# A change to a kernel

A Trainium2 kernel in raw Bass for eight cores. Each change is traced through the code before it is run; then its result is given, and at the end why.

## The inputs

From the reference program:

~~~python
D_MODEL = 1024
BATCH = 8
SEQ = 8192
DEPTH = 1
DEC_BATCH = 16
DEC_SEQ = 32
PAST_LEN = 2048
CHUNK = 64
SGU_CHUNK = 128
N_SGU_HEADS = 4
SGU_WIDTH = D_MODEL // 2
SGU_HEAD_DIM = SGU_WIDTH // N_SGU_HEADS
N_CONV_GROUPS = 4
CONV_WIDTH = D_MODEL // 2
CONV_K = 3
MIX_WIDTH = SGU_WIDTH + CONV_WIDTH
IN_PROJ = 2 * SGU_WIDTH + 3 * CONV_WIDTH
N_MEM = 256
N_MEM_HEADS = 4
MEM_HEAD_DIM = D_MODEL // N_MEM_HEADS
D_FF = -(-8 * D_MODEL // (3 * 256)) * 256
ALPHA = (2.0 * DEPTH) ** 0.25
BETA = (8.0 * DEPTH) ** -0.25
LN_EPS = 1e-5
kernel_name = 'hybrid_sgu_shortconv_memxattn_step'
def setup_inputs(seed: int = 0) -> dict:
    key = jax.random.key(seed)
    ks = iter(jax.random.split(key, 40))
    nrm = lambda shape, scale: jax.random.normal(next(ks), shape, jnp.float32) * scale
    gain = lambda shape: 1.0 + nrm(shape, 0.01)
    L = DEPTH
    return {
        'x_prompt': nrm((BATCH, SEQ, D_MODEL), 1.0),
        'x_sample': nrm((DEC_BATCH, DEC_SEQ, D_MODEL), 1.0),
        'cache_mem_k': nrm((L, DEC_BATCH, N_MEM, N_MEM_HEADS, MEM_HEAD_DIM), 1.0),
        'cache_mem_v': nrm((L, DEC_BATCH, N_MEM, N_MEM_HEADS, MEM_HEAD_DIM), BETA),
        'state_conv': nrm((L, DEC_BATCH, CONV_K - 1, CONV_WIDTH), 1.0),
        'mem_prompt': nrm((BATCH, N_MEM, D_MODEL), 1.0),
        'w_in': nrm((L, D_MODEL, IN_PROJ), D_MODEL ** -0.5),
        'sgu_ln_g': gain((L, N_SGU_HEADS, SGU_HEAD_DIM)),
        'sgu_ln_b': nrm((L, N_SGU_HEADS, SGU_HEAD_DIM), 0.01),
        'w_s': nrm((L, N_SGU_HEADS, SGU_CHUNK, SGU_CHUNK), SGU_CHUNK ** -0.5),
        'b_s': gain((L, N_SGU_HEADS, SGU_CHUNK)),
        'w_conv': nrm((L, CONV_K, CONV_WIDTH), CONV_K ** -0.5),
        'w_out': nrm((L, MIX_WIDTH, D_MODEL), BETA * MIX_WIDTH ** -0.5),
        'ln_mix_g': gain((L, D_MODEL)),
        'ln_mix_b': nrm((L, D_MODEL), 0.01),
        'w_q': nrm((L, D_MODEL, D_MODEL), D_MODEL ** -0.5),
        'w_mem_k': nrm((L, D_MODEL, D_MODEL), D_MODEL ** -0.5),
        'w_mem_v': nrm((L, D_MODEL, D_MODEL), BETA * D_MODEL ** -0.5),
        'w_mem_o': nrm((L, D_MODEL, D_MODEL), BETA * D_MODEL ** -0.5),
        'ln_mem_g': gain((L, D_MODEL)),
        'ln_mem_b': nrm((L, D_MODEL), 0.01),
        'w_gate': nrm((L, D_MODEL, D_FF), D_MODEL ** -0.5),
        'w_up': nrm((L, D_MODEL, D_FF), D_MODEL ** -0.5),
        'w_down': nrm((L, D_FF, D_MODEL), BETA * D_FF ** -0.5),
        'ln_ffn_g': gain((L, D_MODEL)),
        'ln_ffn_b': nrm((L, D_MODEL), 0.01),
    }
~~~

## The kernel

This version passes the check below. Parts that the changes do not touch are left out, as marked.

~~~python
import contextlib
import heapq
import numpy as np
import concourse.bass as bass
import concourse.mybir as mybir
from concourse.bass_utils import run_bass_kernel_spmd
F32 = mybir.dt.float32
BF16 = mybir.dt.bfloat16
FP16 = mybir.dt.float16
AF = mybir.ActivationFunctionType
ALU = mybir.AluOpType
D = 1024
DFF = 2816
NF = DFF // 128
# ... lines 15 to 17 left out
TT = 512
# ... lines 19 to 49 left out
    def bitcast(self, *a, **k):
        return View(self.lease, self.steps + (("bitcast", a, k),))
# ... lines 52 to 83 left out
        self.dma = stream is not None
# ... lines 85 to 88 left out
        self.nbytes = nbytes
# ... lines 90 to 95 left out
        self.table = table
        self.leases = []
class Sched:
# ... lines 99 to 107 left out
    def op(self, eng, fn, reads=(), writes=(), dma=None, dur=0.1, nbytes=0, pkt=8, table=None, dprio=0.0):
        o = Op(eng, fn, dma, dur, self.prio + dprio, nbytes, pkt, len(self.ops), table)
        reads, writes = flat(reads), flat(writes)
        deps = []
        for b in reads:
            deps.extend(b.writers)
            if b.excl:
                deps.extend(r for r in b.readers if r.eng != eng)
        for b in writes:
            deps.extend(b.writers)
            deps.extend(b.readers)
        seen = set()
        for d in deps:
            if d is o or id(d) in seen:
                continue
            seen.add(id(d))
            o.deps.append(d)
        for b in reads:
            b.readers.append(o)
        for b in writes:
            if b.readers:
                b.writers = [o]
                b.readers = []
            else:
                b.writers.append(o)
        for b in {id(b): b for b in list(reads) + list(writes)}.values():
            if b.lease is not None:
                b.lease.ops.append(o)
                o.leases.append(b.lease)
        self.ops.append(o)
        return o
# ... lines 139 to 162 left out
    def order(self):
# ... lines 164 to 168 left out
        dma = {"t": 0.0, "v": 0}
        table = None
# ... lines 171 to 237 left out
        while ev:
            t, _, kind, x = heapq.heappop(ev)
            if kind == 2:
# ... lines 241 to 243 left out
            if kind == 0:
                e = x.eng
                heapq.heappush(ready[e], (x.prio, x.seq, x))
            else:
                e = x
                if kind == 1:
# ... lines 250 to 259 left out
            elif e == "tensor":
                skip, o = [], None
                while ready[e]:
                    c = heapq.heappop(ready[e])
                    got = choose(c[2], t)
                    if got is not None:
                        o = c[2]
                        break
# ... lines 268 to 274 left out
            if e == "scalar" and o.table is not None and table is not None and o.table != table:
                same = [c for c in ready[e] if c[2].table in (None, table) and c[0] < o.prio + 0.25]
                if same:
                    c = min(same)
                    ready[e].remove(c)
                    heapq.heapify(ready[e])
# ... lines 281 to 287 stand in the diff
                occ = o.dur
                if e == "scalar" and o.table is not None:
                    if table is not None and o.table != table:
                        occ += 1.4
                    table = o.table
                o.fin = t + occ
# ... lines 294 to 298 left out
            push(t + occ, 1, e)
# ... lines 300 to 305 left out
    def emit(self, final_wait_eng="sync"):
# ... lines 307 to 319 left out
        for e in QUEUES:
            for o in q[e]:
                best = {}
                dmadeps = {}
                for d in o.deps:
                    if d.dma:
                        if d.cnt > dmadeps.get(d.stream, 0):
# ... lines 327 to 342 left out
        with contextlib.ExitStack() as st:
# ... lines 344 to 346 left out
            for e in QUEUES:
# ... lines 348 to 350 left out
                def body(eng, ops=ops, e=e):
# ... lines 352 to 354 left out
                    for o in ops:
                        for pe_, d in o.best.items():
                            if waited.get(pe_, 0) < d.sig:
                                eng.wait_ge(sems[pe_], d.sig)
                                waited[pe_] = d.sig
                        for s, c in o.dmadeps.items():
                            if dwaited.get(s, 0) < c:
# ... lines 362 to 368 left out
                    if e == final_wait_eng:
                        for s, c in total.items():
                            if dwaited.get(s, 0) < c:
                                eng.wait_ge(dsems[s], c)
                getattr(block, e)(body)
A_PIECES = ["in_v"] + ["in_c%d" % m for m in range(4)] + ["out0", "out1"]
B_PIECES = ["gu%d" % j for j in range(NF // 2)] + ["d%d_%d" % (h, k) for h in range(2) for k in range(3)]
# ... lines 376 to 382 stand in the diff
def piece_cols(name):
    return 3072 if name in ("d0_2", "d1_2") else 4096
def build(NT, debug=False):
    nc = bass.Bass("TRN2", target_bir_lowering=False)
    SEQ = NT * TT
    def din(name, shape, dt=F32):
        return nc.dram_tensor(name, shape, dt, kind="ExternalInput").ap()
    def dout(name, shape, dt=F32):
        return nc.dram_tensor(name, shape, dt, kind="ExternalOutput").ap()
# ... lines 392 to 400 left out
    small = din("small", [128, 36])
# ... lines 402 to 408 left out
    mk_o = dout("mem_k_prompt", [256, D])
    mv_o = dout("mem_v_prompt", [256, D])
    cvp_o = dout("conv_prompt", [128, 8])
# ... lines 412 to 420 stand in the diff
        banks = [st.enter_context(nc.psum_tensor("bank%d" % i, [128, 512], F32)) for i in range(8)]
        S = Sched(nc, banks, {"A": range(8), "B": range(8)})
        op = S.op
        B = {}
        def buf(name, excl=False):
            if name not in B:
                B[name] = Buf(name, excl)
            return B[name]
        NRA, NU = 3, 16
        ra = [T("ra%d" % i, [128, 4096], BF16) for i in range(NRA)]
        rb = T("rb", [128, NU * 1024], BF16)
# ... lines 432 to 434 left out
        F2 = T("F2", [128, 8, TT], FP16)
        hT = T("hT", [128, NF, TT], BF16)
        NXB = 3
        xb = [T("xb%d" % i, [128, D], BF16) for i in range(NXB)]
        vh = T("vh", [128, 4, 512], BF16)
# ... lines 440 to 442 left out
        NSG = 4
        sg = [T("sg%d" % i, [128, TT], F32) for i in range(NSG)]
# ... lines 445 to 451 left out
        ident16 = T("ident16", [128, 128], FP16)
        WT = T("WT", [128, 4, 128], BF16)
        WTS = T("WTS", [64, 4, 64], BF16)
        smallT = T("smallT", [128, 36], F32)
        halo_p = T("halo_p", [128, 4, 2], F32)
        mhalf = T("mhalf", [128, 4], F32)
        NST = 11
# ... lines 459 to 461 left out
        rs = [T("rs%d" % i, [128, 4], F32) for i in range(NST)]
        nm = [T("nm%d" % i, [128, 4], F32) for i in range(NST)]
# ... lines 464 to 467 left out
        FS0, FS1 = [early[:, 2560 + i * 512:3072 + i * 512].rearrange("p (k n) -> p k n", k=8) for i in range(2)]
        FS2 = early[:, 2048:2560].bitcast(FP16).rearrange("p (k n) -> p k n", k=8)
        hS = early[:, 3584:4992].rearrange("p (f n) -> p f n", f=NF)
# ... lines 471 to 476 stand in the diff
            return View(le), Buf("bank", True, le)
        def c_mm(n, cols):
            return n * max(0.056, (cols + 6) / 2400.0)
# ... lines 480 to 483 left out
        def V(fn, reads, writes, cols, **k):
            return op("vector", fn, reads, writes, dur=c_v(cols), **k)
        def A(fn, reads, writes, cols, **k):
            return op("scalar", fn, reads, writes, dur=c_a(cols), **k)
        def P(fn, reads, writes, dur, **k):
            return op("gpsimd", fn, reads, writes, dur=dur, **k)
        def MM(items, reads, writes, cols):
            items = list(items)
# ... lines 492 to 497 left out
        def rot(name, n):
            i = ctr.get(name, 0)
            ctr[name] = i + 1
            return i % n
        rctr = {"A": 0, "B": 0}
# ... lines 503 to 513 stand in the diff
            if r == "B":
                us = units(4, 4)
                return us[0], rb[:, us[0] * 1024:us[0] * 1024 + 4096], tuple(buf("ringB%d" % u) for u in us)
            while (r, rctr[r] % NRA) in pinned:
                rctr[r] += 1
            i = rctr[r] % NRA
            rctr[r] += 1
            return i, ra[i], buf("ringA%d" % i)
        def store(name, src, b, stream, nco=4096):
            dst = wsc[sidx[name]]
# ... lines 524 to 540 stand in the diff
                   dma="r%s%d" % (r, i), nbytes=256 * nco, dprio=dprio)
            else:
                src = wp[widx[name]]
                to = dst[:].bitcast(FP16) if gu else dst
                op("gpsimd", lambda e: e.dma_start(out=to[:, 0:nco], in_=src[:, 0:nco]), [], [b],
                   dma="f%s%d" % (r, i), nbytes=512 * nco, pkt=16, dprio=dprio)
                if t == 0:
                    buf("ld_" + name).writers = [S.ops[-1]]
# ... lines 549 to 564 stand in the diff
        P(lambda e: e.memset(ident[:], 0.0), [], [buf("ident")], 0.3)
        P(lambda e: e.affine_select(out=ident[:], in_=ident[:], compare_op=ALU.not_equal, fill=1.0, base=0,
                                    pattern=[[-1, 128]], channel_multiplier=1), [buf("ident")], [buf("ident")], 0.5)
        P(lambda e: e.tensor_copy(out=ident16[:], in_=ident[:]), [buf("ident")], [buf("ident16")], 0.3)
        P(lambda e: e.memset(halo_p[:], 0.0), [], [buf("halo_p")], 0.3)
        P(lambda e: e.memset(WTS[:], 0.0), [], [buf("WTS")], 0.3)
        op("sync", lambda e: e.dma_start(out=smallT[:], in_=small), [], [buf("small")], dma="c0", nbytes=1 << 14)
        op("sync", lambda e: e.dma_start(out=tmp[0][:], in_=wsT.rearrange("j h i -> j (h i)")), [], [buf("tmp0")], dma="c1", nbytes=1 << 18)
        op("sync", lambda e: e.dma_start(out=sg[0][:], in_=bsr.to_broadcast([128, 512])), [], [buf("sg0")], dma="c2", nbytes=1 << 18)
        for z in range(2):
            op("gpsimd", lambda e, z=z: e.dma_start(out=WTS[z * 32:(z + 1) * 32, :, z * 32:(z + 1) * 32], in_=wsT_s),
               [], [buf("WTS")], dma="c3", nbytes=1 << 15)
        def load_xt(t):
            op("gpsimd", lambda e: e.dma_start(out=F0[:], in_=xpT[:, t]), [], [buf("F0_%d" % s) for s in range(4)],
               dma="xt", nbytes=1 << 21, pkt=16, dprio=-0.7)
        def load_x_rows(c, s):
            op("gpsimd", lambda e: e.dma_start(out=c.x[s], in_=xp[c.t * TT + s * 128:c.t * TT + (s + 1) * 128, :]),
               [], c.bx[s][:1], dma="xr%d_%d" % (c.t, s), nbytes=1 << 19, pkt=4)
        def flip_x(c, s):
            j = rot("xb", NXB)
            V(lambda e: e.tensor_copy(out=xb[j][:], in_=c.x[s]), c.bx[s][:1], [buf("xb%d" % j)], 1024)
            flip(xb[j][:], buf("xb%d" % j), 128, 8, c.F0[:, :, s * 128:(s + 1) * 128], buf(c.pre + "F0_%d" % s), c.pl)
        def load_x(t, after=()):
            i = t % 2
            op("sync", lambda e: e.dma_start(out=xbuf[i][:], in_=xp[t * TT:(t + 1) * TT, :].rearrange("(s p) d -> p s d", p=128)),
               after, [buf("x%d_%d" % (i, s)) for s in range(4)], dma="x%d" % i, nbytes=1 << 21, pkt=4, dprio=-0.1)
        def load_ln(i, after):
            op("sync", lambda e: e.dma_start(out=lng[i][:], in_=ln_g[i].to_broadcast([128, D])), after, [buf("lng%d" % i)],
               dma="cg%d" % i, nbytes=1 << 19, pkt=4)
            op("sync", lambda e: e.dma_start(out=lnb[i][:], in_=ln_b[i].to_broadcast([128, D])), after, [buf("lnb%d" % i)],
               dma="cb%d" % i, nbytes=1 << 19, pkt=4)
        V(lambda e: e.memset(tmp[0][64:128, :].rearrange("p (h i) -> p h i", h=4)[:, :, 0:64], 0.0), [buf("tmp0")], [buf("tmp0")], 256)
        V(lambda e: e.tensor_copy(out=WT[:], in_=tmp[0][:].rearrange("p (h i) -> p h i", h=4)), [buf("tmp0")], [buf("WT")], 512)
        V(lambda e: e.memset(sg[1][:, 0:128], 1.0), [], [buf("sg1")], 128)
        bk, bb = bank("A")
        MM([(bk[:], sg[1][:, 0:128], tmp[0][:], True, True)], [buf("sg1"), buf("tmp0")], [bb], 2048)
        for h in range(4):
            V(lambda e, h=h, bk=bk: e.scalar_tensor_tensor(
                out=biasT[:, h, :], in0=bk[:, h * 128:(h + 1) * 128], scalar=smallT[:, 4 + h:5 + h],
                in1=sg[0][:, h * 128:(h + 1) * 128], op0=ALU.mult, op1=ALU.add), [bb, buf("small"), buf("sg0")], [buf("biasT")], 128)
        bk, bb = bank("A")
        MM([(bk[:], sg[1][0:32, 0:128], tmp[0][0:32, :], True, True)], [buf("sg1"), buf("tmp0")], [bb], 2048)
        for h in range(4):
            V(lambda e, h=h, bk=bk: e.scalar_tensor_tensor(
                out=biasS[:, h, :], in0=bk[:, h * 128:h * 128 + 32], scalar=smallT[:, 4 + h:5 + h],
                in1=sg[0][:, h * 128:h * 128 + 32], op0=ALU.mult, op1=ALU.add), [bb, buf("small"), buf("sg0")], [buf("biasS")], 32)
        def rsqrt_stats(i, SP, n):
            V(lambda e: e.tensor_scalar(out=ve[i][0:SP, 0:n], in0=mv[i][0:SP, 0:n, 1], scalar1=EPS, scalar2=None, op0=ALU.add),
              [buf("mv%d" % i)], [buf("ve%d" % i)], 4)
            P(lambda e: e.tensor_tensor(out=rs[i][0:SP, 0:n], in0=ve[i][0:SP, 0:n], in1=mhalf[0:SP, 0:n], op=ALU.pow),
              [buf("ve%d" % i), buf("mhalf")], [buf("rs%d" % i)], 1.5)
        def sgu_v(bk, bb, SP, emit_out):
            i = 8 + rot("st", 2)
            for h in range(4):
                V(lambda e, h=h: e.bn_stats(out=stat[i][0:SP, h, :], in_=bk[0:SP, h * 128:(h + 1) * 128]),
                  [bb], [buf("stat%d" % i)], 128)
            for h in range(4):
                V(lambda e, h=h: e.bn_aggr(out=mv[i][0:SP, h, :], in_=stat[i][0:SP, h, :]),
# ... lines 623 to 628 left out
        def resid(bk, bb, xv, bx, half, SP, i):
            sl = slice(half * 512, (half + 1) * 512)
# ... lines 631 to 633 left out
        def ln_apply(xv, bx, SP, li, i):
# ... lines 635 to 637 left out
            V(lambda e: e.scalar_tensor_tensor(out=xv, in0=xv, scalar=mv[i][0:SP, 0, 0:1], in1=lng[li][0:SP, :],
                                               op0=ALU.subtract, op1=ALU.mult), bx + [buf("mv%d" % i), buf("lng%d" % li)], bx, 1024)
            V(lambda e: e.scalar_tensor_tensor(out=xv, in0=xv, scalar=rs[i][0:SP, 0:1], in1=lnb[li][0:SP, :],
                                               op0=ALU.mult, op1=ALU.add), bx + [buf("rs%d" % i), buf("lnb%d" % li)], bx, 1024)
        def flip(src, b_src, SP, n, dst, b_dst, pl, own=(), ty=BF16):
# ... lines 643 to 645 left out
            unit, b_unit = (ident, "ident") if ty is BF16 else (ident16, "ident16")
            def fn(e):
                for c in range(n):
                    i_ = e.transpose(pv[:, c * W:(c + 1) * W], src[:, c * 128:(c + 1) * 128], unit[0:SP, 0:SP])
                return i_
            op("tensor", fn, [b_src, buf(b_unit)], [bb], dur=0.07 * n)
            A(lambda e: e.activation(out=dst, in_=pv[:, 0:n * W].rearrange("p (c i) -> p c i", c=n), func=AF.Copy), [bb], [b_dst] + list(own), n * W)
        def to_feature(xv, bx, SP, dst, b_dst, on_pe, pl="A", ty=BF16, own=()):
            j = rot("xb", NXB)
            row = xb[j][0:SP, :].bitcast(ty)
            A(lambda e: e.activation(out=row, in_=xv, func=AF.Copy), bx, [buf("xb%d" % j)], 1024)
            if on_pe:
                flip(row, buf("xb%d" % j), SP, 8, dst, b_dst, pl, own, ty)
            else:
                op("scalar", lambda e: e.dma_start_transpose(out=dst, in_=row), [buf("xb%d" % j)], [b_dst],
                   dma="tr%d" % j, nbytes=1 << 19, pkt=4)
        class Tile:
            pass
        def prompt_tile(t):
# ... lines 665 to 667 left out
            c.pre, c.F0, c.F1, c.vh, c.hold, c.pl = "", F0, F1, vh, False, "A"
# ... lines 669 to 673 left out
        def in_proj_v(c, rg, brg, parts=None):
            parts = parts or [(0, 8, brg)]
            if c.sample:
# ... lines 677 to 680 left out
                def out(i, h):
                    A(lambda e: e.activation(out=tmp[1][0:64, h * 128:(h + 1) * 128], in_=bk[0:64, h * 128:(h + 1) * 128],
                                             func=AF.Identity, scale=rs[i][0:64, h:h + 1], bias=nm[i][0:64, h:h + 1]),
                      [bb, buf("rs%d" % i), buf("nm%d" % i)], [buf("tmp1")], 128)
                sgu_v(bk, bb, 64, out)
                A(lambda e: e.activation(out=vS[:], in_=tmp[1][0:64, :], func=AF.Copy), [buf("tmp1")], [buf("vS")], 512)
                V(lambda e: e.tensor_tensor(out=tmp[1][0:64, :], in0=tmp[1][0:64, :], in1=xin[0][0:64, :], op=ALU.mult),
                  [buf("tmp1"), buf("xin0")], [buf("tmp1")], 512)
                V(lambda e: e.tensor_tensor(out=tmp[1][0:64, :], in0=tmp[1][0:64, :], in1=xin[1][0:64, :], op=ALU.add),
                  [buf("tmp1"), buf("xin1")], [buf("tmp1")], 512)
                op("sync", lambda e: e.dma_start(out=sv_o, in_=tmp[1][0:64, :]), [buf("tmp1")], [], dma="o_sv", nbytes=1 << 17)
                return
            for s in range(4):
                bk, bb = bank(c.pl)
                for k0, k1, bp in parts:
                    MM([(bk[:], c.F0[:, k, s * 128:(s + 1) * 128], rg[:, k * 512:(k + 1) * 512], k == 0, k == 7) for k in range(k0, k1)],
                       [buf(c.pre + "F0_%d" % s), brg, bp], [bb], 512)
# ... lines 698 to 704 stand in the diff
            if c.sample:
                FT, bF, n, nseg, L = FS0, [buf("FS0")], 64, 2, 32
                bk, bb = bank(c.pl)
                MM([(bk[:, g * 64:(g + 1) * 64], rg[:, k * 512 + g * 128:k * 512 + (g + 1) * 128], FT[:, k, :], k == 0, k == 7)
                    for g in range(4) for k in range(8)], bF + [brg], [bb], 64)
                pxin, pgc, pgb, pu = [(bk[:, g * 64:(g + 1) * 64], bb) for g in range(4)]
                dst, b_dst = FS1, [buf("FS1_%d" % (4 + m)), buf("FS1_%d" % m)]
                gain, bias = None, biasS[:, m, None, :]
            else:
                FT, bF, n, nseg, L = c.F0, [buf(c.pre + "F0_%d" % s) for s in range(4)], TT, 1, TT
                dst, b_dst = c.F1, [buf(c.pre + "F1_%d" % (4 + m)), buf(c.pre + "F1_%d" % m)]
# ... lines 716 to 721 left out
            j = rot("cx", 2)
            xs_ = xin[j][:, 0:n]
            cx3 = cx[j][:, 0:nseg * (L + 2)].rearrange("p (g l) -> p g l", g=nseg)
            ac = xs_
            ac3 = ac.rearrange("p (g l) -> p g l", g=nseg)
            bxi, bcx = buf("xin%d" % j), buf("cx%d" % j)
            bac = bxi
            A(lambda e: e.activation(out=xs_, in_=pxin[0], func=AF.Copy), [pxin[1]], [bxi], n)
            if c.sample:
                A(lambda e: e.activation(out=cx3[:, :, 0:2], in_=smallT[:, 20 + 4 * m:24 + 4 * m].rearrange("p (b r) -> p b r", b=2), func=AF.Copy),
                  [buf("small")], [bcx], 4)
            else:
                A(lambda e: e.activation(out=cx3[:, 0, 0:2], in_=halo_p[:, m, :], func=AF.Copy), [buf("halo_p%d" % m), buf("halo_p")], [bcx], 2)
                pgc = proj(1)
            V(lambda e: e.tensor_tensor(out=cx3[:, :, 2:2 + L], in0=pgc[0].rearrange("p (g l) -> p g l", g=nseg),
                                        in1=xs_.rearrange("p (g l) -> p g l", g=nseg), op=ALU.mult), [pgc[1], bxi], [bcx], n)
            if c.sample:
                A(lambda e: e.activation(out=hal_s[:, 4 * m:4 * m + 4].rearrange("p (b r) -> p b r", b=2), in_=cx3[:, :, L:L + 2], func=AF.Copy),
# ... lines 740 to 746 stand in the diff
            if not c.sample:
                pgb = proj(2)
            V(lambda e: e.tensor_tensor(out=dst[:, 4 + m, :], in0=pgb[0], in1=ac, op=ALU.mult), [pgb[1], bac], [b_dst[0]], n)
            bk, bb = bank(c.pl)
            if c.sample:
                MM([(bk[:, 0:64], vS[:, m * 128:(m + 1) * 128], WTS[:, m, :], True, True)], [buf("vS"), buf("WTS")], [bb], 64)
                t_ = tmp[0][:, 0:64]
                V(lambda e: e.scalar_tensor_tensor(out=t_.rearrange("p (g l) -> p g l", g=2), in0=bk[:, 0:64].rearrange("p (g l) -> p g l", g=2),
                                                   scalar=smallT[:, m:m + 1], in1=bias.to_broadcast([128, 2, 32]), op0=ALU.mult, op1=ALU.add),
                  [bb, buf("small"), buf("biasS")], [buf("tmp0")], 64)
                V(lambda e: e.tensor_tensor(out=dst[:, m, :], in0=t_, in1=pu[0], op=ALU.mult), [buf("tmp0"), pu[1]], [b_dst[1]], 64)
                return
            MM([(bk[:, s * 128:(s + 1) * 128], c.vh[:, s, m * 128:(m + 1) * 128], WT[:, m, :], True, True) for s in range(4)],
               [buf(c.pre + "vh%d" % s) for s in range(4)] + [buf("WT")], [bb], 128)
            k = rot("tmp", 2)
            V(lambda e: e.scalar_tensor_tensor(out=tmp[k][:].rearrange("p (s i) -> p s i", s=4), in0=bk[:].rearrange("p (s i) -> p s i", s=4),
                                               scalar=smallT[:, m:m + 1], in1=biasT[:, m, None, :].to_broadcast([128, 4, 128]),
                                               op0=ALU.mult, op1=ALU.add), [bb, buf("small"), buf("biasT")], [buf("tmp%d" % k)], 512)
            pu = proj(3)
            V(lambda e: e.tensor_tensor(out=dst[:, m, :], in0=tmp[k][:], in1=pu[0], op=ALU.mult), [buf("tmp%d" % k), pu[1]], [b_dst[1]], 512)
        def out_half(c, half, rg, brg, li):
            if c.sample:
# ... lines 769 to 771 left out
                src, b_src = ((FS1, [buf("FS1_%d" % k) for k in range(8)]), (FSq, [buf("FSq0"), buf("FSq1")]))[li]
                MM([(bk[0:64, :], src[:, k, :], rg[:, k * 512:(k + 1) * 512], k == 0, k == 7) for k in range(8)], b_src + [brg], [bb], 512)
                resid(bk, bb, xS[:], [buf("xS0"), buf("xS1")], half, 64, c.st)
                if half == 1:
                    ln_apply(xS[:], [buf("xS0"), buf("xS1")], 64, li, c.st)
                    d_, b_ = ((FS0, "FS0"), (FS2, "FS2"))[li]
                    to_feature(xS[:], [buf("xS0"), buf("xS1")], 64, d_[:], buf(b_), True, "B", FP16 if li else BF16, [buf("vS")] if li else [])
                return
            for s in range(4):
                bk, bb = bank("A")
                MM([(bk[:], c.F1[:, k, s * 128:(s + 1) * 128], rg[:, k * 512:(k + 1) * 512], k == 0, k == 7) for k in range(8)],
                   [buf(c.pre + "F1_%d" % k) for k in range(8)] + [brg], [bb], 512)
# ... lines 784 to 790 left out
        def to_tile(c, s, li):
            d_, b_ = ((F0, "F0_%d"), (F2, "F2_%d"))[li]
            to_feature(c.x[s], c.bx[s][:1], 128, d_[:, :, s * 128:(s + 1) * 128], buf(b_ % s), c.t < T_DMA, "B" if li else "A", FP16 if li else BF16)
        def scores(c, hp, rg, brg):
            for h in (2 * hp, 2 * hp + 1):
                for ch in (2 * h, 2 * h + 1):
# ... lines 797 to 800 left out
                    A(lambda e, bk=bk, ch=ch: e.activation(out=F1[:, ch, :], in_=bk[:], func=AF.Exp, scale=1.0 / 16.0),
                      [bb], [buf("F1_%d" % ch)], 512, table="exp")
                norm_p(F1, "F1_", h, TT)
        def norm_p(FT, bn, h, n):
            bk, bb = bank("A")
            MM([(bk[:, 0:n], ones_bf[:], FT[:, 2 * h + mc, :], mc == 0, mc == 1) for mc in range(2)],
               [buf("ones"), buf(bn + str(2 * h)), buf(bn + str(2 * h + 1))], [bb], n)
            A(lambda e: e.activation(out=rden[:, 0:n], in_=bk[:, 0:n], func=AF.Ln), [bb], [buf("rden")], n, table="exp")
            A(lambda e: e.activation(out=rden[:, 0:n], in_=rden[:, 0:n], func=AF.Exp, scale=-1.0), [buf("rden")], [buf("rden")], n, table="exp")
            for mc in range(2):
# ... lines 811 to 817 stand in the diff
                bk, bb = bank("A")
                MM([(bk[:, g * 64:(g + 1) * 64], rg[:, plain(g // 2, g % 2, k)], FS2[:, k, :], k == 0, k == 7)
                    for g in range(4) for k in range(8)], [buf("FS2"), brg], [bb], 64)
                i = rot("sg", NSG)
                A(lambda e: e.activation(out=sg[i][:, 0:128], in_=bk[:, 0:128], func=AF.Silu), [bb], [buf("sg%d" % i)], 128, table="silu")
                V(lambda e: e.tensor_tensor(out=hS[:, 2 * j:2 * j + 2, :], in0=bk[:, 128:256].rearrange("p (f n) -> p f n", f=2),
                                            in1=sg[i][:, 0:128].rearrange("p (f n) -> p f n", f=2), op=ALU.mult),
                  [bb, buf("sg%d" % i)], [buf("hS")], 128)
                return
            for f2 in range(2):
                bks = []
                for g in range(2):
                    bk, bb = bank("B")
# ... lines 831 to 834 left out
                i = rot("sg", NSG)
                f = 2 * j + f2
                A(lambda e, bg=bg, i=i: e.activation(out=sg[i][:], in_=bg[:], func=AF.Silu), [bbg], [buf("sg%d" % i)], 512, table="silu")
                V(lambda e, bu=bu, i=i, f=f: e.tensor_tensor(out=hT[:, f, :], in0=bu[:], in1=sg[i][:], op=ALU.mult),
                  [bbu, buf("sg%d" % i)], [buf("hT%d" % f)], 512)
        def weight_sums(j, rg, brg):
            i, raw, b = slot("B")
            w = [rg[:, i_ * 1024:(i_ + 1) * 1024] for i_ in range(4)]
            a11, a12, a22, a21 = w
            dst = raw[:].bitcast(FP16)
# ... lines 845 to 851 stand in the diff
        def row_sums(first):
            t1, t3, t4 = TB
            own = [buf(n) for n in EARLY] if first else []
            b11, b12, b21, b22 = F2[:, 0:4, H1], F2[:, 0:4, H2], F2[:, 4:8, H1], F2[:, 4:8, H2]
            for o_, x_, y_, r_, w_ in ((t1, b12, b11, F2b, [buf("T1")] + own), (t3, b22, b12, F2b[2:], [buf("T3")] + own),
                                       (b12, b22, t1, F2b[2:] + [buf("T1")], F2b[2:]), (t4, b21, b12, F2b, [buf("T4")] + own)):
                V(lambda e, o_=o_, x_=x_, y_=y_: e.tensor_tensor(out=o_, in0=x_, in1=y_, op=ALU.subtract), r_, w_, 512)
        def gate_up_7(c, j, w):
            t1, t3, t4 = TB
            b11, t2, b21, b22 = F2[:, 0:4, H1], F2[:, 0:4, H2], F2[:, 4:8, H1], F2[:, 4:8, H2]
            (a11, ba11), (a12, ba12), (a22, ba22) = [w["gu", i] for i in range(3)]
            (s1, bs1), (s2, bs2), (s3, bs3), (s4, bs4) = [w["gs", i] for i in range(4)]
            (ba, bba), (bb, bbb) = bank("B"), bank("B")
            def prod(bk, w, x, reads, writes, first):
                items = [(bk[:, f * 256:(f + 1) * 256], w[:, k * 256 + f * 128:k * 256 + (f + 1) * 128], x[:, k, :], first and f == 0 and k == 0)
                         for f in range(2) for k in range(4)]
                def fn(e):
                    for o_, l_, r_, s_ in items:
# ... lines 870 to 894 stand in the diff
                if kp == 0:
                    if half == 0:
                        c.st = 10
                    c.dbk = bank("A")
                bk, bb = c.dbk
                MM([(bk[0:64, :], hS[:, k, :], rg[:, (k - k0) * 512:(k - k0 + 1) * 512], k == 0, k == NF - 1) for k in range(k0, k1)],
                   [buf("hS"), brg], [bb], 512)
                if kp == 2:
                    bx = [buf("xS0"), buf("xS1")]
                    resid(bk, bb, xS[:], bx, half, 64, c.st)
                    if half == 1:
                        ln_apply(xS[:], bx, 64, 2, c.st)
                        op("sync", lambda e: e.dma_start(out=ys, in_=xS[:]), bx, [], dma="o_s", nbytes=1 << 18)
                return
            if kp == 0:
                c.dbk = [bank("B") for _ in range(4)]
            for s in range(4):
                bk, bb = c.dbk[s]
                MM([(bk[:], hT[:, k, s * 128:(s + 1) * 128], rg[:, (k - k0) * 512:(k - k0 + 1) * 512], k == 0, k == NF - 1) for k in range(k0, k1)],
                   [buf("hT%d" % k) for k in range(k0, k1)] + [brg], [bb], 512)
                if kp == 2:
                    bx = c.bx[s]
                    resid(bk, bb, c.x[s], bx, half, 128, 4 + s)
                    if half == 1:
                        ln_apply(c.x[s], bx[:1], 128, 2, 4 + s)
                        op("sync", lambda e, s=s: e.dma_start(out=c.y[s], in_=c.x[s]), bx[:1], [], dma="y%d_%d" % (c.t % 2, s), nbytes=1 << 19, pkt=4)
        fv = F2.rearrange("p f n -> p (f n)").bitcast(BF16)
        hv = hT.rearrange("p f n -> p (f n)")
# ... lines 923 to 926 left out
        VT = vh.rearrange("p s n -> p (s n)").rearrange("p (k m) -> p k m", k=8)
# ... lines 928 to 931 left out
        def fill(name):
            r = "B" if name == "n1" else "A"
            i, dst, b = slot(r)
            pinned.update((r, i + n) for n in range(4 if r == "B" else 1))
            mslot[name] = (dst, b, i)
            return dst, b
        def evac(dst, src, bb, b_dst, cols, i):
            if i % 2 or i == 4:
                A(lambda e: e.activation(out=dst, in_=src, func=AF.Copy), [bb], [b_dst], cols)
            else:
                V(lambda e: e.tensor_copy(out=dst, in_=src), [bb], [b_dst], cols)
        def mem_proj(pn, half, dsto, dT, b_dT, own=()):
            rg, brg = piece("B", "%s%d" % (pn, half), 0, 0.0)
            for mc in range(2):
                bk, bb = bank("B")
                MM([(bk[:], memT[:, k, mc * 128:(mc + 1) * 128], rg[:, k * 512:(k + 1) * 512], k == 0, k == 7) for k in range(8)],
                   [buf("memT"), brg], [bb], 512)
                j = rot("sg", NSG)
                V(lambda e, bk=bk, j=j: e.tensor_copy(out=sg[j][:], in_=bk[:]), [bb], [buf("sg%d" % j)], 512)
                op("scalar", lambda e, j=j, mc=mc: e.dma_start(
                    out=dsto[mc * 128:(mc + 1) * 128, half * 512:(half + 1) * 512], in_=sg[j][:]), [buf("sg%d" % j)], [],
# ... lines 953 to 956 left out
        def fold_m(hp):
            rg, brg = piece("B", "qT%d" % hp, 0, 0.0)
            dst, b_dst = fill("m%d" % hp)
# ... lines 960 to 966 left out
        def fold_n(half, rg, brg):
            dst, b_dst = fill("n%d" % half)
# ... lines 969 to 999 left out
        def run_A(tiles, t):
            def at(f):
# ... lines 1002 to 1032 left out
        def first_A(cS, c, c1):
            def at(f):
# ... lines 1035 to 1082 left out
            for half in range(2):
                at(0.28 + 0.05 * half)
                mem_proj("mk", half, mk_o, KT, buf("KT%d" % half))
            for half in range(2):
                at(0.38 + 0.05 * half)
                fold_m(half)
            for half in range(2):
                at(0.53 + 0.05 * half)
                mem_proj("mv", half, mv_o, VT, buf("VT%d" % half), [buf("vh%d" % s) for s in range(4)])
            for hp in range(2):
                at(0.6 + 0.1 * hp)
                scores(c, hp, *mslot["m%d" % hp][0:2])
            at(0.71)
            for s in range(4):
                to_tile(c1, s, 0)
            at(0.61)
            for i in range(2):
                op("gpsimd", lambda e, i=i: e.dma_start(out=KS[i], in_=kT[1 + i]), [], [buf("KS%d" % i)] + [buf("qF0_%d" % s) for s in range(4)],
                   dma="k%d" % (1 + i), nbytes=1 << 20)
            for half in range(2):
                at(0.63 + 0.05 * half)
                sample_q(half)
                sample_scores(half)
            at(0.69)
            for i in range(2):
                op("gpsimd", lambda e, i=i: e.dma_start(out=VS[i], in_=vS_in[i]), [], [buf("VS%d" % i)] + [buf("qF1_%d" % k) for k in range(8)],
                   dma="k%d" % (3 + i), nbytes=1 << 20)
            sample_pv()
            for half in range(2):
                at(0.73 + 0.06 * half)
                rg, brg = piece("B", "mo%d" % half, 0, 0.0)
# ... lines 1114 to 1125 left out
        def run_B(tiles, t):
            n = NF // 2
            for j in range(n):
                S.prio = t + 1.0 + 0.6 * j / n
                if j == 7:
                    pinned.clear()
                name = "gu%d" % j
                if t > T_SUMS:
                    w = cell_units(j)
                else:
                    rg, brg = piece("B", name, t)
                    if t < T_SUMS:
                        for c in tiles:
                            gate_up(c, j, rg, brg)
                        continue
# ... lines 1141 to 1147 stand in the diff
                for kp in range(3):
                    S.prio = t + 1.6 + 0.2 * half + 0.06 * kp
                    rg, brg = piece("B", "d%d_%d" % (half, kp), t)
                    for c in tiles:
# ... lines 1152 to 1154 left out
        cS.pl = "B"
        cS.t = -1
        for t in range(NT):
            tiles = [prompt_tile(t)]
            if t == 0:
                S.prio = -1.0
                op("gpsimd", lambda e: e.dma_start(out=FS0[:], in_=xsT), [], [buf("FS0")], dma="xst", nbytes=1 << 17, pkt=1, dprio=-0.55)
                op("sync", lambda e: e.dma_start(out=xin[0][0:64, :], in_=sgg_i.to_broadcast([64, 512])), [], [buf("xin0")], dma="c4", nbytes=1 << 17)
                op("sync", lambda e: e.dma_start(out=xin[1][0:64, :], in_=sgb_i.to_broadcast([64, 512])), [], [buf("xin1")], dma="c5", nbytes=1 << 17)
                c1 = prompt_tile(1)
                c1.pre, c1.F0, c1.F1, c1.vh, c1.hold, c1.pl = "q", F0e, F1e, vhe, True, "B"
# ... lines 1166 to 1192 left out
def make_in_maps(inputs, NT):
    f = lambda a: np.ascontiguousarray(np.asarray(a, dtype=np.float32))
    w_in = f(inputs["w_in"][0])
    def kpn(w):
        k, n = w.shape
        return w.reshape(k // 128, 128, n).transpose(1, 0, 2).reshape(128, -1)
    pieces = np.zeros((len(W_PIECES), 128, 4096), np.float32)
    def put(name, w):
        a = kpn(w)
# ... lines 1202 to 1206 left out
    for h in range(2):
        sl = slice(h * 512, (h + 1) * 512)
        put("out%d" % h, f(inputs["w_out"][0])[:, sl])
        put("mk%d" % h, f(inputs["w_mem_k"][0])[:, sl])
        put("mv%d" % h, f(inputs["w_mem_v"][0])[:, sl])
        put("mo%d" % h, f(inputs["w_mem_o"][0])[:, sl])
        put("qT%d" % h, wqT[sl, :])
        put("q%d" % h, f(inputs["w_q"][0])[:, sl])
        for k in range(3):
            put("d%d_%d" % (h, k), f(inputs["w_down"][0])[k * 1024:(k + 1) * 1024, sl])
# ... lines 1217 to 1223 stand in the diff
    w_s = f(inputs["w_s"][0])
    shared = {
        "w_pieces": pieces,
        "w_s_t": np.ascontiguousarray(w_s.transpose(2, 0, 1)),
# ... lines 1228 to 1237 left out
    for c in range(NCORES):
# ... lines 1239 to 1250 left out
        m["small"] = np.ascontiguousarray(np.concatenate([small0, sc.reshape(2, 2, 4, 128).transpose(3, 2, 0, 1).reshape(128, 16)], axis=1))
        in_maps.append(m)
    return in_maps
def run(inputs, NT):
    nc = _get_nc(NT)
    in_maps = make_in_maps(inputs, NT)
    res = run_bass_kernel_spmd(nc, in_maps, core_ids=list(range(NCORES)))
# ... lines 1258 to 1269 left out
~~~

## The check

Each version is built for the chip and then run in the instruction-level simulator with its race detector on. The run must end, and the outputs must be finite and agree with the reference within bounds. A version can fail by a data race, a semaphore race, a deadlock, NaN or inf, wrong values, a read of memory that it has not written, or a refusal by the build. The simulator fills memory that was never written with NaN and refuses most reads of bytes that still belong to an earlier tile.

## Change 1, to the kernel above

~~~diff
--- before.py
+++ after.py
@@ -281,7 +281,7 @@
                     heapq.heappush(ready[e], (o.prio, o.seq, o))
                     o = c[2]
             if o.dma:
-                occ = 1.0 if e == "gpsimd" else 0.08
+                occ = {"gpsimd": 1.0, "scalar": 1.25}.get(e, 0.08)
                 rings[e].append([o.nbytes, t + occ + 0.6, o])
                 dma_step(t)
             else:
@@ -376,7 +376,6 @@
 PRE_PIECES = ["mk0", "mk1", "mv0", "mv1", "qT0", "qT1", "q0", "q1", "mo0", "mo1"]
 W_PIECES = A_PIECES + PRE_PIECES + B_PIECES
 KV_PIECES = ["m0", "m1", "n0", "n1"]
-SUM_PIECES = ["gs%d" % j for j in range(NF // 2)]
 STORE_AT = {"in_v": 2, "in_c0": 2, "in_c1": 2, "in_c2": 2, "in_c3": 2, "out0": 2, "out1": 2}
 STORE_AT.update({"gu%d" % j: j % 2 for j in range(NF // 2)})
 STORE_AT.update({"d%d_%d" % (h, k): 1 for h in range(2) for k in range(3)})
@@ -412,9 +411,10 @@
     cvs_o = dout("conv_sample", [128, 16])
     sv_o = dout("sgu_v_sample", [64, 512])
     widx = {n: i for i, n in enumerate(W_PIECES)}
-    SP_PIECES = A_PIECES + B_PIECES + KV_PIECES + SUM_PIECES
+    SP_PIECES = A_PIECES + B_PIECES + KV_PIECES
     sidx = {n: i for i, n in enumerate(SP_PIECES)}
     wsc = nc.dram_tensor("wsc", [len(SP_PIECES), 128, 4096], BF16, kind="Internal").ap()
+    wcell = nc.dram_tensor("wcell", [NF // 2, 128, 7168], BF16, kind="Internal").ap()
     with contextlib.ExitStack() as st:
         def T(name, shape, dt):
             return st.enter_context(nc.sbuf_tensor(name, shape, dt))
@@ -471,6 +471,7 @@
         EARLY = ["xS0", "xS1", "vS", "FS0", "FS2", "hS", "kst0", "kst1"] + ["FS1_%d" % k for k in range(8)]
         TB = [early[:, i * 1024:(i + 1) * 1024].bitcast(FP16).rearrange("p (k n) -> p k n", k=4) for i in range(3)]
         s5 = [early_t[:, 1536 + i * 512:2048 + i * 512] for i in range(2)]
+        side = [(sg[0][:], "sg0", sg[1][:], "sg1"), (sg[2][:], "sg2", sg[3][:], "sg3"), (s5[0], "s5_0", s5[1], "s5_1")]
         guard_t = T("guard", [1, 1], F32)
         def bank(p):
             le = Lease(p)
@@ -503,11 +504,15 @@
         stored = set()
         pinned = set()
         def units(n, step):
-            u = -(-rctr["B"] // step) * step % NU
-            while u + n > NU and step > 1 or any(("B", (u + i) % NU) in pinned for i in range(n)):
-                u = (u + step) % NU
+            u = -(-rctr["B"] // step) * step
+            while True:
+                if u + n > NU:
+                    u = 0
+                if not any(("B", u + i) in pinned for i in range(n)):
+                    break
+                u += step
             rctr["B"] = u + n
-            return [(u + i) % NU for i in range(n)]
+            return list(range(u, u + n))
         def unit(u):
             return rb[:, u * 1024:(u + 1) * 1024], buf("ringB%d" % u)
         def slot(r):
@@ -524,17 +529,17 @@
             op("sync", lambda e: e.dma_start(out=dst[:, 0:nco], in_=src[:, 0:nco]), [b], [buf("wsc_" + name)],
                dma=stream, nbytes=256 * nco, dprio=0.05)
             stored.add(name)
-        def load_unit(name, n, u, dprio=-0.35):
-            src, (dst, b) = wsc[sidx[name]], unit(u)
-            op("sync", lambda e: e.dma_start(out=dst, in_=src[:, n * 1024:(n + 1) * 1024]), [buf("wsc_" + name)], [b],
-               dma="rB%d" % u, nbytes=1 << 18, dprio=dprio)
+        def load_units(name, n, u, w, dprio):
+            src = wsc[sidx[name]]
+            op("sync", lambda e: e.dma_start(out=rb[:, u * 1024:(u + w) * 1024], in_=src[:, n * 1024:(n + w) * 1024]), [buf("wsc_" + name)],
+               [buf("ringB%d" % (u + i)) for i in range(w)], dma="rB%d" % u, nbytes=w << 18, dprio=dprio)
         def piece(r, name, t, dprio=-0.35):
             i, dst, b = slot(r)
             nco = piece_cols(name)
             gu = name[:2] == "gu"
             if name in stored and r == "B":
-                for n in range(nco // 1024):
-                    load_unit(name, n, i + n, dprio)
+                for n in range(0, nco // 1024, 2):
+                    load_units(name, n, i + n, min(2, nco // 1024 - n), dprio)
             elif name in stored:
                 src = wsc[sidx[name]]
                 op("sync", lambda e: e.dma_start(out=dst[:, 0:nco], in_=src[:, 0:nco]), [buf("wsc_" + name)], [b],
@@ -549,16 +554,31 @@
                 if name in sidx and t >= STORE_AT.get(name, 0):
                     store(name, dst, b, "w%s%d" % (r, i), nco)
             return (dst[:].bitcast(FP16) if gu else dst), b
-        CELL = (("gs", 0), ("gu", 0), ("gu", 1), ("gs", 1), ("gs", 2), ("gs", 3), ("gu", 2))
+        CELL = ((("gs", 0), ("gu", 0)), (("gu", 1), ("gs", 1)), (("gs", 2), ("gs", 3), ("gu", 2)))
         def cell_units(j):
-            out = {}
-            for (kind, n), u in zip(CELL, units(7, 1)):
-                load_unit("%s%d" % (kind, j), n, u)
-                v, b = unit(u)
-                out[kind, n] = (v.bitcast(FP16), b)
+            out, at = {}, 0
+            for group in CELL:
+                n = len(group)
+                us = units(n, 1)
+                dst, src = rb[:, us[0] * 1024:(us[0] + n) * 1024], wcell[j][:, at * 1024:(at + n) * 1024]
+                op("sync", lambda e, dst=dst, src=src: e.dma_start(out=dst, in_=src), [buf("cell%d" % j)], [buf("ringB%d" % u) for u in us],
+                   dma="rB%d" % us[0], nbytes=n << 18, dprio=-0.35)
+                for name, u in zip(group, us):
+                    v, b = unit(u)
+                    out[name] = (v.bitcast(FP16), b)
+                at += n
             return out
-        def cell_parts(rg, brg, sm, bsm):
-            return {(kind, n): ((rg, sm)[kind == "gs"][:, n * 1024:(n + 1) * 1024], (brg, bsm)[kind == "gs"][n]) for kind, n in CELL}
+        def cell_parts(j, rg, brg, sm, bsm):
+            out, at = {}, 0
+            for group in CELL:
+                for kind, n in group:
+                    src, b = (rg, brg) if kind == "gu" else (sm, bsm)
+                    out[kind, n] = (src[:, n * 1024:(n + 1) * 1024], b[n])
+            for kind, n, w, at in (("gu", 0, 2, 1), ("gu", 2, 1, 6), ("gs", 0, 1, 0), ("gs", 1, 1, 3), ("gs", 2, 2, 4)):
+                src, b = (rg, brg) if kind == "gu" else (sm, bsm)
+                op("sync", lambda e, src=src, n=n, w=w, at=at: e.dma_start(out=wcell[j][:, at * 1024:(at + w) * 1024], in_=src[:, n * 1024:(n + w) * 1024].bitcast(BF16)),
+                   [b[n + i] for i in range(w)], [buf("cell%d" % j)], dma="w" + b[n].name, nbytes=w << 18, dprio=0.05)
+            return out
         S.prio = -2.0
         P(lambda e: e.memset(ones_bf[:], 1.0), [], [buf("ones")], 0.3)
         P(lambda e: e.memset(mhalf[:], -0.5), [], [buf("mhalf")], 0.3)
@@ -698,7 +718,7 @@
                 def out(i, h, bk=bk, bb=bb, s=s):
                     A(lambda e: e.activation(out=c.vh[:, s, h * 128:(h + 1) * 128], in_=bk[:, h * 128:(h + 1) * 128],
                                              func=AF.Identity, scale=rs[i][:, h:h + 1], bias=nm[i][:, h:h + 1]),
-                      [bb, buf("rs%d" % i), buf("nm%d" % i)], [buf(c.pre + "vh%d" % s)], 128)
+                      [bb, buf("rs%d" % i), buf("nm%d" % i)], [buf(c.pre + "vh%d" % s)], 310)
                 sgu_v(bk, bb, 128, out)
         def in_proj_c(c, m, rg, brg):
             w0 = 8 + 3 * m
@@ -740,7 +760,7 @@
                   [bcx], [buf("hal_s")], 4)
             else:
                 A(lambda e: e.activation(out=halo_p[:, m, :], in_=cx3[:, 0, L:L + 2], func=AF.Copy), [bcx], [buf("halo_p%d" % m)], 2)
-            A(lambda e: e.activation(out=ac3, in_=cx3[:, :, 0:L], func=AF.Copy, scale=smallT[:, w0:w0 + 1]), [bcx, buf("small")], [bac], n)
+            A(lambda e: e.activation(out=ac3, in_=cx3[:, :, 0:L], func=AF.Copy, scale=smallT[:, w0:w0 + 1]), [bcx, buf("small")], [bac], n + 100)
             for k in (1, 2):
                 V(lambda e, k=k: e.scalar_tensor_tensor(out=ac3, in0=cx3[:, :, k:k + L], scalar=smallT[:, w0 + k:w0 + k + 1], in1=ac3,
                                                         op0=ALU.mult, op1=ALU.add), [bcx, bac, buf("small")], [bac], n)
@@ -811,7 +831,7 @@
                 V(lambda e, mc=mc: e.tensor_tensor(out=FT[:, 2 * h + mc, :], in0=FT[:, 2 * h + mc, :], in1=rden[:, 0:n], op=ALU.mult),
                   [buf("rden"), buf(bn + str(2 * h + mc))], [buf(bn + str(2 * h + mc))], n)
         def plain(g, f2, k):
-            b_ = ((0, 1), (3, 2))[g][k // 4]
+            b_ = ((3, 2), (0, 1))[g][k // 4]
             return slice(b_ * 1024 + (k % 4) * 256 + f2 * 128, b_ * 1024 + (k % 4) * 256 + (f2 + 1) * 128)
         def gate_up(c, j, rg, brg):
             if c.sample:
@@ -845,7 +865,6 @@
             s1, s2, s3, s4 = [dst[:, i_ * 1024:(i_ + 1) * 1024] for i_ in range(4)]
             for o_, x_, y_, f_ in ((s1, a21, a22, ALU.add), (s3, a11, a21, ALU.subtract), (s2, s1, a11, ALU.subtract), (s4, a12, s2, ALU.subtract)):
                 V(lambda e, o_=o_, x_=x_, y_=y_, f_=f_: e.tensor_tensor(out=o_, in0=x_, in1=y_, op=f_), [brg] + ([b] if f_ is ALU.subtract else []), [b], 512)
-            store("gs%d" % j, raw, b, "wB%d" % i)
             return dst, b
         H1, H2 = slice(0, 256), slice(256, 512)
         F2b = [buf("F2_%d" % s) for s in range(4)]
@@ -870,25 +889,26 @@
                         i_ = e.matmul(o_, lhsT=l_, rhs=r_, start=s_, stop=True, skip_group_check=True)
                     return i_
                 op("tensor", fn, reads, writes, dur=c_mm(8, 256))
-            i5, ia, ib = rot("s5", 2), rot("sg", NSG), rot("sg", NSG)
-            b5, bsa, bsb = buf("s5_%d" % i5), buf("sg%d" % ia), buf("sg%d" % ib)
+            i5 = rot("side", 3)
+            (p5, b5), (up, bup) = (side[i5][0], buf(side[i5][1])), (side[i5][2], buf(side[i5][3]))
             pair = lambda x: x.rearrange("p (f n) -> p f n", f=2)
             bh = [buf("hT%d" % f) for f in (2 * j, 2 * j + 1)]
             prod(bb, s1, t1, [bs1, buf("T1")], [bbb, bba], True)
-            A(lambda e: e.activation(out=s5[i5], in_=bb[:], func=AF.Copy), [bbb], [b5], 512)
+            A(lambda e: e.activation(out=p5, in_=bb[:], func=AF.Copy), [bbb], [b5], 512)
             prod(ba, a11, b11, [ba11] + F2b[:2], [bba], True)
             A(lambda e: e.activation(out=bb[:], in_=ba[:], func=AF.Copy), [bba], [bbb], 512)
             prod(ba, a12, b21, [ba12] + F2b[:2], [bba], False)
             prod(bb, s2, t2, [bs2] + F2b[2:], [bbb], False)
-            A(lambda e: e.activation(out=sg[ia][:], in_=ba[:], func=AF.Silu), [bba], [bsa], 512, table="silu")
-            V(lambda e: e.tensor_tensor(out=ba[:], in0=bb[:], in1=s5[i5], op=ALU.add), [bbb, b5], [bba], 512)
+            A(lambda e: e.activation(out=up, in_=ba[:], func=AF.Copy), [bba], [bup], 512)
+            V(lambda e: e.tensor_tensor(out=ba[:], in0=bb[:], in1=p5, op=ALU.add), [bbb, b5], [bba], 512)
             prod(bb, s3, t3, [bs3, buf("T3")], [bbb], False)
             prod(ba, s4, b22, [bs4] + F2b[2:], [bba], False)
-            V(lambda e: e.tensor_tensor(out=s5[i5], in0=bb[:], in1=s5[i5], op=ALU.add), [bbb, b5], [b5], 512)
-            A(lambda e: e.activation(out=sg[ib][:], in_=ba[:], func=AF.Silu), [bba], [bsb], 512, table="silu")
+            V(lambda e: e.tensor_tensor(out=p5, in0=bb[:], in1=p5, op=ALU.add), [bbb, b5], [b5], 512)
+            A(lambda e: e.activation(out=p5, in_=p5, func=AF.Silu), [b5], [b5], 512, table="silu")
             prod(bb, a22, t4, [ba22, buf("T4")], [bbb], False)
-            V(lambda e: e.tensor_tensor(out=hT[:, 2 * j:2 * j + 2, H1], in0=pair(bb[:]), in1=pair(sg[ia][:]), op=ALU.mult), [bbb, bsa], bh, 512)
-            V(lambda e: e.tensor_tensor(out=hT[:, 2 * j:2 * j + 2, H2], in0=pair(s5[i5]), in1=pair(sg[ib][:]), op=ALU.mult), [b5, bsb], bh, 512)
+            A(lambda e: e.activation(out=bb[:], in_=bb[:], func=AF.Silu), [bbb], [bbb], 512, table="silu")
+            V(lambda e: e.tensor_tensor(out=hT[:, 2 * j:2 * j + 2, H2], in0=pair(ba[:]), in1=pair(p5), op=ALU.mult), [bba, b5], bh, 512)
+            V(lambda e: e.tensor_tensor(out=hT[:, 2 * j:2 * j + 2, H1], in0=pair(bb[:]), in1=pair(up), op=ALU.mult), [bbb, bup], bh, 512)
         def down(c, half, kp, rg, brg):
             k0, k1 = kp * 8, min(NF, kp * 8 + 8)
             if c.sample:
@@ -1141,7 +1161,7 @@
                 if j == 0:
                     row_sums(t == T_SUMS)
                 if t == T_SUMS:
-                    w = cell_parts(rg, brg, *weight_sums(j, rg, brg))
+                    w = cell_parts(j, rg, brg, *weight_sums(j, rg, brg))
                 for c in tiles:
                     gate_up_7(c, j, w)
             for half in range(2):
@@ -1217,7 +1237,7 @@
     wg, wu = f(inputs["w_gate"][0]), f(inputs["w_up"][0])
     for j in range(NF // 2):
         sl = slice(j * 256, (j + 1) * 256)
-        blocks = [kpn(w) for w in (wg[0:512, sl], wg[512:1024, sl], wu[512:1024, sl], wu[0:512, sl])]
+        blocks = [kpn(w) for w in (wu[0:512, sl], wu[512:1024, sl], wg[512:1024, sl], wg[0:512, sl])]
         pieces[W_PIECES.index("gu%d" % j)] = np.concatenate(blocks, axis=1)
     def featT(x, n):
         return f(x).reshape(n, 8, 128).transpose(2, 1, 0)
~~~

### Trace

1. Hunks in the diff's order.
- Scheduler: `occ` of a scalar-issued DMA becomes 1.25 in the cost model.
- `SUM_PIECES` goes; `wsc` shrinks; new DRAM `wcell` [11, 128, 7168] BF16.
- `side`: three pairs of scratch over sg0..3 and s5_0, s5_1.
- `units`: contiguous ranges, no wrap inside a group.
- `load_unit` becomes `load_units` (w units, stream `rB<u>`); `piece` loads two units at a time.
- `CELL` grouped 2, 2, 3; `cell_units` loads from `wcell`; `cell_parts` stores five spans there on streams `w` + buffer name.
- Two cost figures (310, n + 100).
- `plain` table swapped; `weight_sums` loses its store; `gate_up_7` rewritten; call of `cell_parts` gains `j`; host block order becomes up, up, gate, gate.

2. Cost hunks. They move order. `op` still records every read and write dependency, and `emit` still prints `eng.wait_ge` for `o.best` and `o.dmadeps`. Order changes cannot drop a wait, and each dependency that `op` records points to an op created earlier.

3. `units` by hand. From rctr 0: group of 2 gives 0,1; of 2 gives 2,3; of 3 gives 4,5,6; then 7,8; 9,10; 11,12,13; then 14,15 with rctr 16; next `u + n > NU` sets u = 0. A 4-aligned slot at rctr 7 gives 8; at 13 gives 16, hence 0. Can the loop spin for ever? Only if every candidate range is pinned. The visible B pin is `n1`, four units out of 16, cleared at `j == 7`; candidates remain. Columns stay inside `NU * 1024`, so no access leaves `rb`.

4. Can one `rB<u>` semaphore have two loads in flight? Take X on rB2 writing units 2,3 and a later Y on rB2 writing 2,3,4. Y lists `ringB2` in writes, so `deps.extend(b.writers)` and `deps.extend(b.readers)` tie it to X or to X's reader of unit 2, which waited for X's whole count. The Trainium skill's DMA page warns that two in-flight DMAs sharing a semaphore can meet each other's wait; here both always share unit u, the first unit of each, so they are serial. An odd tail (nco 3072: n = 0 w 2, n = 2 w 1) keeps this property.

5. `wcell` layout. Reader order: gs0 at 0, gu0 1, gu1 2, gs1 3, gs2 4, gs3 5, gu2 6. Writer table: gu n=0 w=2 at=1 fills 1,2; gu 2 at 6; gs 0 at 0; gs 1 at 3; gs 2 w=2 at 4,5. All seven filled, each with the matching block. Bytes: w << 18 is 128 × 1024 × 2 × w, right. Group offsets in `cell_units` run 0, 2, 4, matching.

6. Who writes `wcell` before the first read? At `t == T_SUMS` every j of 0..10 passes `cell_parts(j, ...)`; for `t > T_SUMS` `cell_units(j)` reads `[buf("cell%d" % j)]`. The five stores have no reader between, so `b.writers.append(o)` keeps all five, and the load depends on each. The stores also depend on one another as writers, merely serial.

7. Store sources. gs stores read `b[n + i]`, written by the V sums, whose `[b]` is the four-unit tuple returned by `slot("B")`; gu stores read the units `piece` loaded. `src[...].bitcast(BF16)` views FP16 as a 2-byte type, no cast, legal from sync. `src`, `n`, `w`, `at` are bound as defaults; `j` is a parameter. Are the `wringB<u>` streams serial? The same stream recurs only after unit u is rewritten, and that rewrite takes the earlier store as a reader dependency. Within one j, the gu and gs slots are distinct four-unit slots: streams offset 0, 2 and 0, 1, 2 of different bases. `b[n].name` needs an attribute whose class line is left out; `Buf(name, excl)` takes a name, nothing printed speaks against it.

8. Semaphore count: the new streams are at most twelve (offsets 0, 1, 2 of four slots). The Trainium skill gives 256 per core; the total cannot be formed from the printed lines, and the growth is small.

9. Algebra of `gate_up_7` with new blocks: a11 = wu[0:512], a12 = wu[512:], a22 = wg[512:], a21 = wg[0:512]. Sums: s1 = a21+a22, s2 = s1−a11, s3 = a11−a21, s4 = a12−s2; t1 = b12−b11, t3 = b22−b12, t2 = b22−t1, t4 = b21−t2.
- bb = P5 = s1·t1, saved to p5. ba = P1. bb = P1. ba += a12·b21: up for H1, copied to `up`.
- bb += s2·t2: U2. ba = U2 + P5. bb += s3·t3: U3. ba += s4·b22: up for H2.
- p5 = U3 + P5: expanding, a21·b12 + a22·b22, gate for H2; Silu is taken in place.
- bb += a22·t4: gate for H1; Silu in PSUM.
- H2 = ba × p5, H1 = bb × up. Both are silu(gate) × up.

10. PSUM bits. The skill's PSUM page says ScalarE and VectorE writes leave `has_written` alone. The `True` products start each bank and set all 512 columns' bits; later products with `start` false add onto the engine-written bb and ba. Silu over bb in place is an fp32 write after the last product, so nothing accumulates on it. Each V op takes one PSUM input: `bb` with p5, `ba` with p5, `bb` with up. Legal.

11. Bank ordering. Copy of ba into `up` reads bba; the V write of ba takes that reader. Product s3 into bb takes the V read of bb. Product a22 takes the V read forming p5. Silu on bb takes that product, and V for H1 takes Silu. Every pair on a bank is tied, so no collision.

12. Scratch. `side` rotates 0, 1, 2, 0; each use names sg or s5 buffers, so the next Copy into p5 takes the last V reader. Does s5 overlap live early data? s5 covers 2-byte columns 3072..5119, over FS1 and `hS`. The first T1 write at T_SUMS lists all `EARLY` names, and p5's Copy follows a product reading `T1`; the `up` Copy follows ba products behind `[bbb, bba]` of that same product. Ordered. TB ends at 3072, no overlap with s5.

13. Plain path. `plain(0, ...)` picks blocks 3, 2: wg[0:512] for k < 4, wg[512:] after. `plain(1, ...)` picks 0, 1: wu. In the sample branch g // 2 = 0 lands in columns 0..127, which take Silu; right. The prompt weight lines 831 to 834 are left out.

14. hT. H2 is written first, then H1, both on `bh`; the second appends as writer, so `down` waits on both. New block order in `weight_sums` keeps `a11, a12, a22, a21 = w`, agreeing with the host order.

15. Weighing. No fault stands. Gate now comes from the longer fp16 sums where up did before, a similar rounding size. The riskiest new access is the multi-unit `wcell` load into `rb`; `[buf("cell%d" % j)], [buf("ringB%d" % u) for u in us]` closes it. The forecast is that the version passes; the remaining doubt lies in left-out lines.

Verdict before the run: it passes the check (chance of passing: 87 in 100).

### Result

The version passed the check. It also gave the right result on a Trainium2 chip.

## Why change 1 passed

A near version failed with a semaphore race:

~~~text
SemaphoreRace: SP (I-35460) waits for semaphore $178 d_wcgu0 >= 80, which can be met by SP (I-35452) (incremented it to 80) and also by SP (I-35458) (incremented it to 96): on hardware the wait may pass after either.
~~~

From that version to this one:

~~~diff
--- before.py
+++ after.py
@@ -578,5 +578,5 @@
                 src, b = (rg, brg) if kind == "gu" else (sm, bsm)
                 op("sync", lambda e, src=src, n=n, w=w, at=at: e.dma_start(out=wcell[j][:, at * 1024:(at + w) * 1024], in_=src[:, n * 1024:(n + w) * 1024].bitcast(BF16)),
-                   [b[n + i] for i in range(w)], [buf("cell%d" % j)], dma="wc%s%d" % (kind, n), nbytes=w << 18, dprio=0.05)
+                   [b[n + i] for i in range(w)], [buf("cell%d" % j)], dma="w" + b[n].name, nbytes=w << 18, dprio=0.05)
             return out
         S.prio = -2.0
~~~

The place most likely to break is the set of stores into `wcell`, where the next j may be issued while the last j's store is in flight. The line that keeps it right is `dma="w" + b[n].name`. The stream follows the first ring unit that the store reads. It recurs only after that unit is rewritten, and in `op` the rewrite takes `deps.extend(b.readers)`, which includes the earlier store. So one store per semaphore is in flight.

The near version differs in that line alone: `dma="wc%s%d" % (kind, n)` gives `d_wcgu0` to every j. Each DMA adds 16, so 80 is the fifth store (j = 4) and 96 the sixth (j = 5). Those stores write different buffers (`cell4`, `cell5`) and can read different ring slots, so nothing orders them. The SP wait for 80 can be met with j = 5's increments. The message does not name the waiter's work; likely it is a later store to `cell4` or a rewrite of its ring units.

The rule comes from the message and from the Trainium skill's DMA page: two DMAs in flight on one semaphore can let a wait for the earlier one's count pass before the earlier data has landed. The near version on a chip: not run.

The trace in hindsight. The forecast was right. Step 7 decided it: the same stream "recurs only after unit u is rewritten", and the rewrite depends on the earlier store. Step 4 gives the same argument for the loads. The last step names the `wcell` load as the riskiest access, while the near version shows it was the store's stream name, which step 7 had closed. Step 7's `b[n].name` rested on the left-out `Buf` class, step 13 left the prompt weights to unseen lines, and step 8 formed no semaphore total; the passing build and right chip result settle these for this version. Recounted: units 14, 15 then 0; seven blocks at 0 to 6; at most twelve streams.

To carry over. When a change adds DMA stores in a loop, check for each stream name that the next store on it is ordered after the last one's full count, or after every wait for that count. Naming the stream after the buffer whose rewrite waits for the store gives that, if the stream recurs only after that rewrite; naming it after the kind of data need not.
